# Score matmuls of the recurrent heads cut to the blocks that are used, on 64-column tiles, with a matching PSUM gather

A Trainium2 kernel in raw Bass, reviewed for correctness before it was run.

## The reference

~~~python
import jax, jax.numpy as jnp
from jax import lax
import numpy as np
D_MODEL = 2048
BATCH = 1
SEQ = 256
DEPTH = 1
CHUNK = 64
EPS = 1e-6
ATTN_HEADS = 16
ATTN_KV_HEADS = 2
ATTN_HEAD_DIM = 64
ATTN_GROUP = ATTN_HEADS // ATTN_KV_HEADS
ATTN_WIDTH = ATTN_HEADS * ATTN_HEAD_DIM
ATTN_KV_WIDTH = ATTN_KV_HEADS * ATTN_HEAD_DIM
WINDOW = 128
WINDOW_CHUNKS = WINDOW // CHUNK
HG_WIDTH = D_MODEL - ATTN_WIDTH
HG_EXPAND = 128
HG_HEADS = HG_WIDTH // HG_EXPAND
HG_KEY_DIM = HG_EXPAND
HG_VAL_DIM = HG_WIDTH // HG_HEADS
HG_KEY_WIDTH = HG_HEADS * HG_KEY_DIM
D_MIX = ATTN_WIDTH + HG_WIDTH
D_FF = 5632
CONV_WIDTH = 3
SPLIT_SIZES = (ATTN_WIDTH, ATTN_KV_WIDTH, ATTN_KV_WIDTH, HG_KEY_WIDTH, HG_KEY_WIDTH, HG_WIDTH, HG_WIDTH)
SPLIT_POINTS = tuple(int(s) for s in np.cumsum(SPLIT_SIZES)[:-1])
D_IN_PROJ = int(sum(SPLIT_SIZES))
kernel_name = "hybrid_swa_hgrn2_convffn"
def rms_norm(x, gain):
    xf = x.astype(jnp.float32)
    y = xf * lax.rsqrt(jnp.mean(xf * xf, axis=-1, keepdims=True) + EPS)
    return (y * gain.astype(jnp.float32)).astype(x.dtype)
def alibi_slopes(n_heads):
    return jnp.asarray(np.array([2.0 ** (-8.0 * (h + 1) / n_heads) for h in range(n_heads)], dtype=np.float32))
def sliding_window_attention(q, k, v, q_gain, k_gain, sinks):
    B, S = q.shape[0], q.shape[1]
    nc = S // CHUNK
    qc = rms_norm(q.reshape(B, nc, CHUNK, ATTN_KV_HEADS, ATTN_GROUP, ATTN_HEAD_DIM), q_gain)
    kc = rms_norm(k.reshape(B, nc, CHUNK, ATTN_KV_HEADS, ATTN_HEAD_DIM), k_gain)
    vc = v.reshape(B, nc, CHUNK, ATTN_KV_HEADS, ATTN_HEAD_DIM)
    def band(t):
        tp = jnp.pad(t, ((0, 0), (WINDOW_CHUNKS - 1, 0), (0, 0), (0, 0), (0, 0)))
        return jnp.concatenate([tp[:, j:j + nc] for j in range(WINDOW_CHUNKS)], axis=2)
    kb, vb = band(kc), band(vc)
    scores = jnp.einsum('bnqhgd,bnkhd->bnhgqk', qc, kb).astype(jnp.float32) * (ATTN_HEAD_DIM ** -0.5)
    chunk_idx = jnp.arange(nc)
    q_pos = chunk_idx[:, None] * CHUNK + jnp.arange(CHUNK)[None, :]
    k_pos = (chunk_idx[:, None] - (WINDOW_CHUNKS - 1)) * CHUNK + jnp.arange(WINDOW)[None, :]
    dist = jnp.abs(q_pos[:, :, None] - k_pos[:, None, :]).astype(jnp.float32)
    valid = k_pos >= 0
    slopes = alibi_slopes(ATTN_HEADS).reshape(ATTN_KV_HEADS, ATTN_GROUP)
    scores = scores - slopes[None, None, :, :, None, None] * dist[None, :, None, None, :, :]
    scores = jnp.where(valid[None, :, None, None, None, :], scores, -1e30)
    sink = jnp.broadcast_to(sinks.astype(jnp.float32).reshape(1, 1, ATTN_KV_HEADS, ATTN_GROUP, 1, 1),
                            scores.shape[:-1] + (1,))
    probs = jax.nn.softmax(jnp.concatenate([scores, sink], axis=-1), axis=-1)[..., :-1]
    out = jnp.einsum('bnhgqk,bnkhd->bnqhgd', probs.astype(vb.dtype), vb)
    return out.reshape(B, S, ATTN_WIDTH)
def hgrn2(q, f, i, g, lower_bound, norm_gain):
    B, S = q.shape[0], q.shape[1]
    nc = S // CHUNK
    out_dtype = q.dtype
    qf = jax.nn.silu(q.astype(jnp.float32))
    forget = lower_bound + (1.0 - lower_bound) * jax.nn.sigmoid(f.astype(jnp.float32))
    kf = 1.0 - forget
    log_f = jnp.log(forget)
    def to_chunks(t, d):
        return t.reshape(B, nc, CHUNK, HG_HEADS, d).transpose(1, 0, 3, 2, 4)
    xs = (to_chunks(qf, HG_KEY_DIM), to_chunks(kf, HG_KEY_DIM),
          to_chunks(log_f, HG_KEY_DIM), to_chunks(i.astype(jnp.float32), HG_VAL_DIM))
    causal = jnp.tril(jnp.ones((CHUNK, CHUNK), dtype=bool))
    def step(state, inp):
        q_c, k_c, lf_c, v_c = inp
        b = jnp.cumsum(lf_c, axis=-2)
        rel = b[..., :, None, :] - b[..., None, :, :]
        decay = jnp.exp(jnp.where(causal[:, :, None], rel, -jnp.inf))
        scores = jnp.einsum('bhtd,bhsd,bhtsd->bhts', q_c, k_c, decay)
        intra = jnp.einsum('bhts,bhsv->bhtv', scores, v_c)
        inter = jnp.einsum('bhtd,bhdv->bhtv', q_c * jnp.exp(b), state)
        b_last = b[..., -1:, :]
        new_state = (jnp.exp(b_last)[..., 0, :, None] * state
                     + jnp.einsum('bhsd,bhsv->bhdv', k_c * jnp.exp(b_last - b), v_c))
        return new_state, intra + inter
    state0 = jnp.zeros((B, HG_HEADS, HG_KEY_DIM, HG_VAL_DIM), jnp.float32)
    _, ys = lax.scan(step, state0, xs)
    o = ys.transpose(1, 0, 3, 2, 4).reshape(B, S, HG_HEADS, HG_VAL_DIM)
    o = rms_norm(o, norm_gain)
    o = o * jax.nn.silu(g.astype(jnp.float32)).reshape(B, S, HG_HEADS, HG_VAL_DIM)
    return o.reshape(B, S, HG_WIDTH).astype(out_dtype)
def conv_ffn(h, w_up, conv_w, conv_b, w_down):
    S = h.shape[1]
    u = h @ w_up
    up = jnp.pad(u, ((0, 0), (CONV_WIDTH - 1, 0), (0, 0)))
    u = sum(conv_w[j] * up[:, j:j + S] for j in range(CONV_WIDTH)) + conv_b
    a, b = jnp.split(u, 2, axis=-1)
    return (jax.nn.silu(a) * b) @ w_down
def setup_inputs(seed: int = 0) -> dict:
    key = jax.random.key(seed)
    ks = jax.random.split(key, 16)
    nrm = jax.random.normal
    return {
        "x": nrm(ks[0], (BATCH, SEQ, D_MODEL), jnp.float32),
        "attn_norm": 1.0 + 0.02 * nrm(ks[1], (DEPTH, D_MODEL), jnp.float32),
        "w_in": nrm(ks[2], (DEPTH, D_MODEL, D_IN_PROJ), jnp.float32) * D_MODEL ** -0.5,
        "q_norm": 1.0 + 0.02 * nrm(ks[3], (DEPTH, ATTN_HEAD_DIM), jnp.float32),
        "k_norm": 1.0 + 0.02 * nrm(ks[4], (DEPTH, ATTN_HEAD_DIM), jnp.float32),
        "attn_sinks": 0.5 * nrm(ks[5], (DEPTH, ATTN_HEADS), jnp.float32),
        "hg_lb_logits": 0.5 * nrm(ks[6], (DEPTH + 1, HG_KEY_WIDTH), jnp.float32),
        "hg_norm": 1.0 + 0.02 * nrm(ks[7], (DEPTH, HG_VAL_DIM), jnp.float32),
        "w_out": nrm(ks[8], (DEPTH, D_MIX, D_MODEL), jnp.float32) * D_MIX ** -0.5,
        "ffn_norm": 1.0 + 0.02 * nrm(ks[9], (DEPTH, D_MODEL), jnp.float32),
        "w_ffn_up": nrm(ks[10], (DEPTH, D_MODEL, 2 * D_FF), jnp.float32) * D_MODEL ** -0.5,
        "ffn_conv_w": nrm(ks[11], (DEPTH, CONV_WIDTH, 2 * D_FF), jnp.float32) * CONV_WIDTH ** -0.5,
        "ffn_conv_b": 0.01 * nrm(ks[12], (DEPTH, 2 * D_FF), jnp.float32),
        "w_ffn_down": nrm(ks[13], (DEPTH, D_FF, D_MODEL), jnp.float32) * D_FF ** -0.5,
    }
def reference(x, attn_norm, w_in, q_norm, k_norm, attn_sinks, hg_lb_logits, hg_norm, w_out,
              ffn_norm, w_ffn_up, ffn_conv_w, ffn_conv_b, w_ffn_down):
    lower_bounds = jnp.cumsum(jax.nn.softmax(hg_lb_logits.astype(jnp.float32), axis=0), axis=0)
    for l in range(DEPTH):
        h = rms_norm(x, attn_norm[l])
        p = h @ w_in[l]
        aq, ak, av, hq, hf, hi, hg = jnp.split(p, SPLIT_POINTS, axis=-1)
        attn_out = sliding_window_attention(aq, ak, av, q_norm[l], k_norm[l], attn_sinks[l])
        hg_out = hgrn2(hq, hf, hi, hg, lower_bounds[l], hg_norm[l])
        mix = jnp.concatenate([attn_out, hg_out], axis=-1)
        x = x + mix @ w_out[l]
        h = rms_norm(x, ffn_norm[l])
        x = x + conv_ffn(h, w_ffn_up[l], ffn_conv_w[l], ffn_conv_b[l], w_ffn_down[l])
    return x
_drawn_inputs = setup_inputs
def setup_inputs(seed=0):
    import zlib
    import numpy as np
    out = dict(_drawn_inputs(seed))
    spreads = {}
    factors = {'attn_norm': 3.967,
     'q_norm': 8.0,
     'k_norm': 8.0,
     'attn_sinks': 8.0,
     'hg_norm': 6.236,
     'ffn_norm': 11.593,
     'ffn_conv_b': 24.499}
    for name, (base, spread) in spreads.items():
        noise = np.random.default_rng([zlib.crc32(name.encode()), seed]).standard_normal(out[name].shape)
        drawn = base * np.exp(spread * noise) if base else spread * noise
        out[name] = __import__('jax').numpy.asarray(drawn.astype(out[name].dtype))
    for name, factor in factors.items():
        out[name] = (out[name] * factor).astype(out[name].dtype)
    return out
~~~

## The kernel before

This version passed the check below.

Parts that the change does not touch are left out, as marked.

~~~python
import concourse.bass as bass
from concourse import mybir
from contextlib import ExitStack
F32 = mybir.dt.float32
F32R = mybir.dt.float32r
I32 = mybir.dt.int32
ACT = mybir.ActivationFunctionType
ALU = mybir.AluOpType
AX = mybir.AxisListType.X
P = 128
D_MODEL, SEQ, CHUNK = 2048, 256, 64
EPS = 1e-6
HEADS, KV_HEADS, HEAD_DIM = 16, 2, 64
HG_HEADS, HG_DIM = 8, 128
D_FF, CONV = 5632, 3
KT = D_MODEL // P
KT_FF = D_FF // P
TT = SEQ // P
RING = 4
FREE = 1
BANK_PAIRS = 2
GC = 256
GT = 512
Q_GROUPS = HEADS * HEAD_DIM // GC
PAIRS = HG_HEADS // 2
COL_Q, COL_KV = 0, HEADS * HEAD_DIM
COL_HQ = COL_KV + 2 * KV_HEADS * HEAD_DIM
COL_HF = COL_HQ + HG_HEADS * HG_DIM
COL_HI = COL_HF + HG_HEADS * HG_DIM
COL_HG = COL_HI + HG_HEADS * HG_DIM
BLOCK = 4
LEVELS = [4, 8, 16, 32, 64]
MASKED_LEVELS = LEVELS[:-1]
NL = len(LEVELS)
HALF = P // 2
UP_GROUPS = D_FF // GC
OUT_GROUPS = D_MODEL // GT
NORM_ROUNDS = [(0, 0), (1, 0), (0, 1), (1, 1), (2, 0), (2, 1), (3, 0), (3, 1)]
NORM_ROUNDS_OF_UNIT = [3, 4, 6, 8]
Q_F0 = 1 + Q_GROUPS
QUADS_OUT = KT // 8
Q_OUT = Q_F0 + 4 * PAIRS
Q_UP = Q_OUT + QUADS_OUT * OUT_GROUPS
Q_DOWN = Q_UP + 2 * UP_GROUPS
DOWN_UNITS = KT_FF // 2
G_OUT = 0
G_UP = G_OUT + OUT_GROUPS
G_DOWN = G_UP + 2 * UP_GROUPS
KEYS = P + (SEQ - CHUNK)
FAR = -1e34
EXP_MAX = 2.0 ** 62
FORGET_MIN = 2.0 ** -63
def hybrid_layer(nc, x, attn_norm, w_in, q_norm, k_norm, sinks, lb_logits, hg_norm, w_out,
                 ffn_norm, w_up, conv_w, conv_b, w_down, out):
    ctx = ExitStack()
    with ctx:
        def sb(name, shape, dt=F32):
            return ctx.enter_context(nc.sbuf_tensor(name, shape, dt))
        def sem(name):
            return ctx.enter_context(nc.semaphore(name))
        xt = sb("xt", [P, TT, D_MODEL])
        hs = sb("hs", [P, KT, 2 * SEQ], F32R)
        raw = sb("raw", [P, RING, 1024])
        w_hi = sb("w_hi", [P, RING, 1024], F32R)
        w_lo = sb("w_lo", [P, RING, 1024], F32R)
        ident = sb("ident", [P, P])
        head_mean = sb("head_mean", [P, P])
        all_mean = sb("all_mean", [P, P])
        slopes = sb("slopes", [P, HEADS])
        sink = sb("sink", [P, HEADS])
        eps = sb("eps", [P, 1])
        rows = sb("rows", [P, 1 + 1 + CONV, P])
        N_SMALL = 2 * HG_HEADS + 3 + 2 * KT
        N_CONV = 2 * D_FF // P
        cols = sb("cols", [P, N_SMALL + (1 + CONV) * N_CONV])
        lb = sb("lb", [P, HG_HEADS])
        one_lb = sb("one_lb", [P, HG_HEADS])
        lb_t = sb("lb_t", [P, 4, HG_HEADS])
        q_gain = sb("q_gain", [P, 1])
        ss = sb("ss", [P, TT])
        ss_part = sb("ss_part", [P, TT, OUT_GROUPS])
        x_rms_row = sb("x_rms_row", [P, SEQ])
        K_GAIN = 2 * HG_HEADS + 1
        HG_GAIN = 2 * HG_HEADS + 2
        X_GAIN = [2 * HG_HEADS + 3, 2 * HG_HEADS + 3 + KT]
        C_BIAS = N_SMALL
        def conv_col(tap):
            return N_SMALL + (1 + tap) * N_CONV
        def region(name, size):
            sb(name, [P, size // 4])
            return [nc.sbuf_base - size, nc.sbuf_base]
        def sb_at(place, name, shape, dt=F32):
            size = 4
            for n in shape[1:]:
                size *= n
            start = place[0]
            place[0] += size
            place[0] += -place[0] % 32
            assert place[0] <= place[1], name
            return nc.alloc_sbuf_tensor_at(name, shape, dt, offset=start)
        small = region("small_region", 8448)
        place = list(small)
        level_mask = sb_at(place, "level_mask", [P, NL - 1, TT, HALF])
        block_mask = sb_at(place, "block_mask", [P, TT, P])
        tile_start = sb_at(place, "tile_start", [P, 2 * SEQ])
        dist = sb_at(place, "dist", [P, KEYS])
        place = list(small)
        U = sb_at(place, "U", [P, 2, SEQ + 2])
        C = sb_at(place, "C", [P, 2, 2, SEQ])
# ... lines 110 to 112 left out
        FE = sb_at(place, "FE", [P, 2, SEQ])
        setup_place = list(place)
        QE = sb_at(place, "QE", [P, 2, SEQ])
        GE = sb_at(place, "GE", [P, 2, SEQ])
        IE = sb_at(place, "IE", [P, 2, SEQ])
        V = sb_at(place, "V", [P, 2, TT, P])
        SG = sb_at(place, "SG", [P, 2 * SEQ])
        SQ = sb_at(place, "SQ", [P, 2 * SEQ])
        RS = sb_at(place, "RS", [P, 2 * SEQ])
        ST = sb_at(place, "ST", [P, 2, 3, P])
        shared = list(place)
        K = sb_at(place, "K", [P, 2, SEQ])
        LF = sb_at(place, "LF", [P, 2 * SEQ])
        B = sb_at(place, "B", [P, 2 * SEQ])
        XK = sb_at(place, "XK", [P, NL, 2 * SEQ])
        attention_place = list(place)
        QB = sb_at(place, "QB", [P, 2 * SEQ])
        KB = sb_at(place, "KB", [P, 2 * SEQ])
        twice_centre = sb_at(place, "twice_centre", [P, 2 * SEQ // BLOCK])
        E = sb_at(place, "E", [P, NL + 1, 2, 2 * SEQ // 2])
        place = list(setup_place)
        SM = sb_at(place, "SM", [P, 8, P])
        mask_work = sb_at(place, "mask_work", [P, NL, P])
        place = list(attention_place)
        kz = sb_at(place, "kz", [P, KV_HEADS * 2, SEQ])
        vt = sb_at(place, "vt", [P, 3, P])
        QN = sb_at(place, "QN", [P, 2, SEQ])
        PR = sb_at(place, "PR", [P, 4, KEYS])
# ... lines 141 to 143 left out
        PT = sb_at(place, "PT", [P, 2, 2, 2, 2, P])
# ... lines 145 to 151 left out
        bank = [ctx.enter_context(nc.psum_tensor(f"bank{i}", [P, 512], F32)) for i in range(8)]
# ... lines 153 to 187 left out
        centre_made = sem("centre_made")
        i_copied, i_transposed, v_made, levels_made, st_written, st_turn, st_made = (
            sem("i_copied"), sem("i_transposed"), sem("v_made"), sem("levels_made"),
            sem("st_written"), sem("st_turn"), sem("st_made"))
        o_made, o_squared, o_mean, o_ln, o_rs = (
# ... lines 193 to 214 left out
        CROSS, WITHIN = slice(P, 2 * P), 2 * P
        def level_columns(l):
            return l // 4, (l % 4) * P
        def halves(ap, width):
# ... lines 219 to 222 left out
        def _(sp):
# ... lines 224 to 230 left out
            for i in range(2):
                c = slice(i * HEAD_DIM, (i + 1) * HEAD_DIM)
                sp.dma_start(rows[2 * HG_HEADS:2 * HG_HEADS + 1, 0, c], q_norm).then_inc(small_loaded, 16)
                sp.dma_start(rows[K_GAIN:K_GAIN + 1, 0, c], k_norm).then_inc(small_loaded, 16)
# ... lines 235 to 274 left out
        def _(pool):
# ... lines 276 to 299 left out
            pool.wait_ge(x_transposed, 2 * KT // 4)
            pool.memset(XK[:, :, :], 0.0).then_inc(xk_cleared, 1)
        @block.scalar
        def _(act):
# ... lines 304 to 318 left out
            def h_hi_round(which, k, t, n, out_b):
                act.wait_ge(x_transposed, n + 1)
                for i in range(4):
                    col = X_GAIN[which] + 4 * k + i
                    last = act.activation(hs[:, 4 * k + i, t * P:(t + 1) * P], out_b[:, i * P:(i + 1) * P],
                                          ACT.Identity, scale=cols[:, col:col + 1])
                last.then_inc(h_hi, 1)
            for t in range(TT):
                act.wait_ge(x_loaded[t], 16)
# ... lines 328 to 434 left out
            def i_slot(j, quad):
                sigmoid_exp(j * 3 + 1, bank_q, quad - 1)
                make_hi(quad + 1, 0)
                act.wait_ge(exponents_made, j * 2 + 2)
                act.activation(E[:, NL, 1, :].rearrange("p (h t) -> p h t", h=2),
                               halves(B[:, :], P)[1], ACT.Exp)
                act.activation(E[:, 4:NL, :, :], E[:, 4:NL, :, :], ACT.Exp)
                act.activation(E[:, NL, 0, :], E[:, NL, 0, :], ACT.Exp)
                act.activation(KB[:, :], QB[:, :], ACT.Exp, scale=-0.5)
                act.activation(QB[:, :], QB[:, :], ACT.Exp, scale=0.5).then_inc(decays_made, 1)
                sigmoid_rest(j * 3 + 1)
                for i in range(1, RING):
# ... lines 447 to 456 left out
            def f_slot_of_next(j, quad):
# ... lines 458 to 470 left out
                act.copy(mix[:, bass.ds(j * 2 + KT // 2, 2), 0:SEQ],
                         RS[:, :].rearrange("p (a t) -> p a t", a=2)).then_inc(hg_hi, 1)
            q_slot(0, Q_F0 + 1, attention_ends=True)
            with act.Fori(0, PAIRS - 1) as j:
                i_slot(j, j * 4 + Q_F0 + 2)
# ... lines 476 to 481 left out
            def second_norm(n):
                act.wait_ge(groups_evacuated, G_OUT + n + 1 + BANK_PAIRS)
                c = slice(n * GT, (n + 1) * GT)
                for t in range(TT):
                    act.activation(squares[:, t, c], xt[:, t, c], ACT.Square,
# ... lines 487 to 545 left out
            for n in range(OUT_GROUPS):
                for u in range(n * DOWN_UNITS, (n + 1) * DOWN_UNITS):
                    if u >= 2 * RING:
                        make_hi(Q_DOWN + u // RING, u % RING)
                    if n and u == n * DOWN_UNITS + 2 * RING:
                        store(n - 1)
            c = slice((OUT_GROUPS - 1) * GT, OUT_GROUPS * GT)
            for t in range(TT):
                act.wait_ge(last_added, t + 1)
# ... lines 555 to 557 left out
        def _(dve):
# ... lines 559 to 571 left out
            def h_lo_round(which, k, t, n, out_b):
                dve.wait_ge(h_hi, n + 1)
                for i in range(4):
                    col = X_GAIN[which] + 4 * k + i
                    tokens = slice(t * P, (t + 1) * P)
                    last = dve.scalar_tensor_tensor(hs[:, 4 * k + i, SEQ + t * P:SEQ + (t + 1) * P],
                                                    out_b[:, i * P:(i + 1) * P], cols[:, col:col + 1],
                                                    hs[:, 4 * k + i, tokens].bitcast(F32),
                                                    ALU.mult, ALU.subtract)
                last.then_inc(h_lo, 1)
            dve.memset(head_mean[:, :], 0.0).then_inc(mask_step, 1)
            dve.wait_ge(mask_step, 1)
            for h in range(2):
                s = slice(h * HEAD_DIM, (h + 1) * HEAD_DIM)
                dve.memset(head_mean[s, s], 1.0 / HEAD_DIM)
            for t in range(TT):
                dve.wait_ge(x_rs, t + 1)
                for k in range(KT // 4):
                    c = slice(k * GT, (k + 1) * GT)
                    dve.tensor_scalar(squares[:, t, c], xt[:, t, c], ss[:, t:t + 1], None, ALU.mult)\
                        .then_inc(x_scaled, 1)
# ... lines 593 to 633 left out
            for l, w in enumerate(MASKED_LEVELS):
                dve.tensor_scalar(mask_work[:, l, :], SM[:, 0, :], float(w), None, ALU.is_ge)
            dve.tensor_scalar(mask_work[:, NL - 1, :], ints[:, 2, :], 0.0, None, ALU.is_ge).then_inc(mask_step, 1)
            dve.wait_ge(mask_step, 5)
            for l, w in enumerate(MASKED_LEVELS):
                dve.scalar_tensor_tensor(mask_work[:, l, :], SM[:, 0, :], 2.0 * w,
                                         mask_work[:, l, :], ALU.is_lt, ALU.mult)
            for t in range(TT):
                dve.scalar_tensor_tensor(block_mask[:, t, :], SM[:, 0, :], float(BLOCK),
                                         mask_work[:, NL - 1, :], ALU.is_lt, ALU.mult)
            first, second = slice(0, CHUNK), slice(CHUNK, P)
            dve.memset(dist[first, CHUNK:P], FAR)
            dve.memset(dist[first, P + 2 * CHUNK:P + 3 * CHUNK], FAR)
            dve.memset(dist[second, P:P + CHUNK], FAR).then_inc(mask_step, 1)
            dve.wait_ge(mask_step, 6)
            for l, w in enumerate(MASKED_LEVELS):
                _, work_right = halves(mask_work[:, l, :], w)
                _, before_right = halves(SM[:, 4, :], w)
                for t in range(TT):
                    last = dve.tensor_tensor(level_mask[:, l, t, :].rearrange("p (n w) -> p n w", w=w),
                                             work_right, before_right, ALU.mult)
            last.then_inc(masks_made, 1)
            for half in range(2):
                dve.memset(kz[(1 - half) * HEAD_DIM:(2 - half) * HEAD_DIM, half::2, :], 0.0)\
# ... lines 658 to 740 left out
            def scale_k(l):
                w = LEVELS[l]
                k_left, _ = halves(K[:, :, :].rearrange("p a t -> p (a t)"), w)
                x_left, _ = halves(XK[:, l, :], w)
                return dve.tensor_tensor(x_left, k_left, E[:, l, 0, :].rearrange("p (n w) -> p n w", w=w),
                                         ALU.mult)
# ... lines 747 to 750 left out
                return dve.tensor_tensor(e, q_right, e, ALU.mult)
            def q_slot(j, quad, attention_ends=False):
                clamp(j * 3)
                make_lo(quad + 1, 0)
                dve.wait_ge(forget_scaled, j * 2 + 2)
                fe = FE[:, :, :].rearrange("p a t -> p (a t)")
                dve.tensor_scalar(fe, fe, FORGET_MIN, None, ALU.max).then_inc(forget_made, 1)
                dve.wait_ge(forget_made, j + 1)
                dve.tensor_scalar(K[:, :, :].rearrange("p a t -> p (a t)"), fe, -1.0, 1.0,
                                  ALU.mult, ALU.add).then_inc(k_made, 1)
                make_lo(quad + 1, 1)
                if attention_ends:
                    att_mix_lo(Q_GROUPS - 1)
                dve.wait_ge(log_made, j + 1)
                dve.tensor_tensor_scan(B[:, :], tile_start[:, :], LF[:, :], 0.0, ALU.mult, ALU.add)\
                    .then_inc(sum_made, 1)
                make_lo(quad + 1, 2)
                dve.wait_ge(sum_made, j + 1)
                for l in range(4):
                    left_exponents(l)
                    last = right_exponents(l)
                last.then_inc(exponents_made, 1)
                make_lo(quad + 1, 3)
                in_blocks = B[:, :].rearrange("p (n w) -> p n w", w=BLOCK)
                centre = twice_centre[:, :].rearrange("p (n w) -> p n w", w=1)
                dve.tensor_tensor(centre, in_blocks[:, :, 1:2], in_blocks[:, :, 2:3], ALU.add)\
                    .then_inc(centre_made, 1)
                for l in range(4, NL):
                    left_exponents(l)
                    right_exponents(l)
                left_exponents(NL)
                dve.wait_ge(centre_made, j + 1)
                dve.scalar_tensor_tensor(QB[:, :].rearrange("p (n w) -> p n w", w=BLOCK), in_blocks, 2.0,
                                         centre.broadcast_to([P, 2 * SEQ // BLOCK, BLOCK]),
                                         ALU.mult, ALU.subtract).then_inc(exponents_made, 1)
            def i_slot(j, quad):
                clamp(j * 3 + 1)
                dve.wait_ge(xk_cleared, 1)
                make_lo(quad + 1, 0)
                dve.wait_ge(decays_made, j * 2 + 1)
                for l in range(4):
                    scale_k(l)
                dve.wait_ge(sg_made, j * 3 + 2)
                q = QE[:, :, :].rearrange("p a t -> p (a t)")
                dve.tensor_tensor(q, bank_q[:, :], SG[:, :], ALU.mult).then_inc(silu_q, 1)
                make_lo(quad + 1, 1)
                dve.wait_ge(decays_made, j * 2 + 2)
                for l in range(4, NL):
                    scale_k(l)
                dve.tensor_tensor(E[:, NL, 0, :].rearrange("p (h t) -> p h t", h=2), K[:, :, 0:P],
                                  E[:, NL, 0, :].rearrange("p (h t) -> p h t", h=2), ALU.mult)
                dve.tensor_tensor(KB[:, :], K[:, :, :].rearrange("p a t -> p (a t)"), KB[:, :], ALU.mult)
                make_lo(quad + 1, 2)
                dve.wait_ge(silu_q, j + 1)
                for l in range(NL + 1):
                    scale_q(l)
                dve.tensor_tensor(QB[:, :], q, QB[:, :], ALU.mult).then_inc(q_scaled, 1)
                make_lo(quad + 1, 3)
            def gather_scores(j, h):
                n = j * 2 + h
                dve.wait_ge(levels_made, n + 1)
                st = ST[:, h, 0:TT, :].rearrange("p t c -> p (t c)")
                banks = bank_scores[h]
                b, at = level_columns(NL - 1)
                _, st_right = halves(st, HALF)
                dve.tensor_copy(st_right, banks[b][:, at:at + P].rearrange("p (t c) -> p t c", t=TT))\
                    .then_inc(st_written, 1)
                dve.tensor_copy(ST[:, h, TT, :], banks[1][:, CROSS])
                for l, w in enumerate(MASKED_LEVELS):
                    b, at = level_columns(l)
                    _, st_right = halves(st, w)
                    dve.wait_ge(st_written, n * NL + l + 1)
                    dve.sem_inc(st_turn, 1)
                    dve.copy_predicated(
                        st_right,
                        level_mask[:, l, :, :].rearrange("p t c -> p (t c)").bitcast(I32)
                        .rearrange("p (n w) -> p n w", w=w),
                        banks[b][:, at:at + P].rearrange("p (n w) -> p n w", w=w)).then_inc(st_written, 1)
                dve.wait_ge(st_written, (n + 1) * NL)
                dve.sem_inc(st_turn, 1)
                dve.copy_predicated(st, block_mask[:, :, :].rearrange("p t c -> p (t c)").bitcast(I32),
                                    banks[1][:, WITHIN:WITHIN + TT * P]).then_inc(st_made, 1)
            def g_slot(j, quad):
                make_lo(quad + 1, 0)
                make_lo(quad + 1, 1)
                gather_scores(j, 0)
                make_lo(quad + 1, 2)
                gather_scores(j, 1)
                make_lo(quad + 1, 3)
            def f_slot_of_next(j, quad):
                clamp(j * 3 + 2)
                make_lo(quad + 1, 0)
                dve.wait_ge(sg_made, j * 3 + 3)
                ge = GE[:, :, :].rearrange("p a t -> p (a t)")
                dve.tensor_tensor(ge, bank_g[:, :], SG[:, :], ALU.mult).then_inc(silu_g, 1)
                make_lo(quad + 1, 1)
                dve.wait_ge(o_rs, j + 1)
                dve.tensor_tensor(SQ[:, :], RS[:, :], bank_o[:, :], ALU.mult).then_inc(o_normed, 1)
                dve.wait_ge(o_normed, j + 1 + FREE)
                dve.scalar_tensor_tensor(RS[:, :], SQ[:, :], cols[:, HG_GAIN:HG_GAIN + 1], ge,
                                         ALU.mult, ALU.mult).then_inc(o_gated, 1)
                make_lo(quad + 1, 2)
                make_lo(quad + 1, 3)
                dve.wait_ge(hg_hi, j + 1)
                rows_of = bass.ds(j * 2 + KT // 2, 2)
                dve.tensor_tensor(mix[:, rows_of, SEQ:2 * SEQ],
                                  RS[:, :].rearrange("p (a t) -> p a t", a=2),
                                  mix[:, rows_of, 0:SEQ].bitcast(F32), ALU.subtract).then_inc(hg_lo, 1)
            q_slot(0, Q_F0 + 1, attention_ends=True)
            with dve.Fori(0, PAIRS - 1) as j:
                i_slot(j, j * 4 + Q_F0 + 2)
                g_slot(j, j * 4 + Q_F0 + 3)
                f_slot_of_next(j, j * 4 + Q_F0 + 4)
                q_slot(j + 1, j * 4 + Q_F0 + 5)
            i_slot(PAIRS - 1, Q_OUT - 2)
            g_slot(PAIRS - 1, Q_OUT - 1)
            f_slot_of_next(PAIRS - 1, Q_OUT)
            def add_to_x(group, units, n):
                dve.wait_ge(units_used, units + RING)
                c = bass.ds(n * GT, GT)
                for t in range(TT):
                    last = dve.tensor_tensor(xt[:, t, c], xt[:, t, c], pair_of(group)[t][:, :], ALU.add)
                last.then_inc(groups_evacuated, 1)
            def second_norm(n):
                for t in range(TT):
                    h_lo_round(1, n, t, (KT // 4 + n) * TT + t, bank[4 + t])
            for i in range(RING):
                make_lo(Q_OUT + 2, i)
            for n in range(1, OUT_GROUPS):
                add_to_x(G_OUT + n - 1, (Q_OUT + n * QUADS_OUT) * RING, n - 1)
                make_lo(Q_OUT + 2 * n + 1, 0)
# ... lines 882 to 929 left out
            for n in range(OUT_GROUPS):
                for u in range(n * DOWN_UNITS, (n + 1) * DOWN_UNITS):
                    if u >= 2 * RING:
                        make_lo(Q_DOWN + u // RING, u % RING)
                    if n and u == n * DOWN_UNITS + RING - 1:
                        add_to_x(G_DOWN + n - 1, Q_DOWN * RING + n * DOWN_UNITS, n - 1)
            c = slice((OUT_GROUPS - 1) * GT, OUT_GROUPS * GT)
            for t in range(TT):
                if t == 0:
# ... lines 939 to 944 left out
        def _(pe):
            def transpose(dst, src, n=P):
                return pe.transpose(dst, src, ident[0:n, 0:n])
            def norm_round(n):
# ... lines 949 to 952 left out
                for i in range(4):
                    last = transpose(bank[4 + n % 4][:, i * P:(i + 1) * P],
                                     squares[:, t, (4 * k + i) * P:(4 * k + i + 1) * P])
                last.then_inc(x_transposed, 1)
            def second_norm(n):
                pe.wait_ge(groups_evacuated, G_OUT + n + 1 + BANK_PAIRS)
                if n:
                    pe.wait_ge(h_lo, (KT // 4 + n) * TT)
                for t in range(TT):
                    for i in range(4):
                        last = transpose(bank[4 + t][:, i * P:(i + 1) * P],
                                         xt[:, t, (4 * n + i) * P:(4 * n + i + 1) * P])
                    last.then_inc(x_transposed, 1)
            def unit_channels(quad, i, group):
                pe.wait_ge(units_split, quad * RING + i + 1 + RING)
                banks = pair_of(group)
                for k in range(4):
                    for b in range(2):
                        c = slice(k * GC + b * P, k * GC + (b + 1) * P)
                        x_k = hs[:, 4 * i + k, :]
                        pe.matmul(banks[b][:, :], w_hi[:, i, c], x_k, start=(i == 0 and k == 0), stop=False)
                        last = pe.matmul(banks[b][:, 0:SEQ], w_lo[:, i, c], x_k[:, 0:SEQ], start=False,
                                         stop=(i == RING - 1 and k == 3))
                last.then_inc(units_used, 1)
            def unit_w_in(quad, i, dst):
                pe.wait_ge(units_split, quad * RING + i + 1 + RING)
                for k in range(4):
                    x_hi, x_lo = hs[:, 4 * i + k, 0:SEQ], hs[:, 4 * i + k, SEQ:2 * SEQ]
                    for b in range(2):
                        c = slice(k * GC + b * P, k * GC + (b + 1) * P)
                        o = dst[:, b * SEQ:(b + 1) * SEQ]
                        pe.matmul(o, w_hi[:, i, c], x_hi, start=(i == 0 and k == 0 and b == 0), stop=False,
                                  skip_group_check=True)
                        pe.matmul(o, w_hi[:, i, c], x_lo, start=False, stop=False, skip_group_check=True)
                        last = pe.matmul(o, w_lo[:, i, c], x_hi, start=False,
                                         stop=(i == RING - 1 and k == 3), skip_group_check=True)
                last.then_inc(units_used, 1)
            def unit_tokens(quad, i, group, src, k0, k_all, signal_first_tile=False):
                pe.wait_ge(units_split, quad * RING + i + 1 + RING)
                banks = pair_of(group)
                for t in range(TT):
                    for k in range(2):
                        hi, lo = w_hi[:, i, k * GT:(k + 1) * GT], w_lo[:, i, k * GT:(k + 1) * GT]
                        x_hi = src[:, k0 + k, t * P:(t + 1) * P]
                        x_lo = src[:, k0 + k, SEQ + t * P:SEQ + (t + 1) * P]
                        pe.matmul(banks[t][:, :], x_hi, hi, start=(k0 + k == 0), stop=False)
                        pe.matmul(banks[t][:, :], x_hi, lo, start=False, stop=False)
                        last = pe.matmul(banks[t][:, :], x_lo, hi, start=False, stop=(k0 + k == k_all - 1))
                    if t == 0 and signal_first_tile:
                        last.then_inc(first_tile_done, 1)
                last.then_inc(units_used, 1)
            pe.wait_ge(pool_done, 1)
            norm_round(0)
# ... lines 1006 to 1009 left out
            for i in range(RING):
                pe.wait_ge(h_lo, NORM_ROUNDS_OF_UNIT[i])
                unit_w_in(0, i, bank[0])
                if i == 0:
# ... lines 1014 to 1016 left out
                    for c in range(1 + CONV):
                        at = N_SMALL + c * N_CONV
                        last = transpose(bank[3][:, at:at + N_CONV], rows[0:N_CONV, 1 + c, :], N_CONV)
                    last.then_inc(rows_transposed, 1)
            unit_w_in(1, 0, bank[1])
            pe.wait_ge(att_squared, 1)
            pe.matmul(bank[7][:, 0:SEQ], head_mean[:, :], SQ[:, 0:SEQ], start=True, stop=True)\
                .then_inc(att_mean, 1)
            pe.wait_ge(v_copied, 1)
# ... lines 1026 to 1030 left out
            def scores(g, pair):
                kv = g // (Q_GROUPS // KV_HEADS)
                if g * 2 + pair:
                    pe.wait_ge(biased, g * 4 + 2 * pair)
                rows_of = [slice(half * HEAD_DIM, (half + 1) * HEAD_DIM) for half in range(2)]
                for half in range(2):
                    r = rows_of[half]
                    pe.matmul(bank_s[half][:, 0:P], QN[r, pair, 0:P], kz[r, kv * 2 + half, 0:P],
                              start=True, stop=True)
                for half in range(2):
                    r = rows_of[half]
                    pe.matmul(bank_s[half][:, P:KEYS], QN[r, pair, P:2 * P], kz[r, kv * 2 + half, CHUNK:SEQ],
                              start=True, stop=True).then_inc(scores_made, 1)
            def turn_p(g, h):
                n = g * 4 + h
                out_b = bank_p[h % 2]
                pe.wait_ge(p_scaled, n + 1)
                if n >= 2:
                    pe.wait_ge(pt_made, n - 1)
                transpose(out_b[:, 0:P], PR[:, h, 0:P])
                transpose(out_b[:, P:2 * P], PR[:, h, P:2 * P])
                transpose(out_b[0:CHUNK, 2 * P:3 * P], PR[:, h, 2 * P:KEYS]).then_inc(p_transposed, 1)
            def times_v(g):
                pe.wait_ge(pt_made, g * 4 + 4)
                if g:
                    pe.wait_ge(att_lo, g)
                kv = g // (Q_GROUPS // KV_HEADS)
                c = slice(kv * HEAD_DIM, (kv + 1) * HEAD_DIM)
                o = [bank_o_att[half * HEAD_DIM:(half + 1) * HEAD_DIM, :]
                     .rearrange("p (a t q) -> p a t q", a=2, t=TT) for half in range(2)]
                for half in range(2):
                    pe.matmul(o[half][:, :, 0, :], vt[:, 0, c], PT[:, g % 2, 0, half, :, :], start=True, stop=True)
                for half in range(2):
                    pe.matmul(o[half][:, :, 1, :], vt[:, 1, c], PT[:, g % 2, 1, half, :, :], start=True, stop=False)
                for half in range(2):
                    last = pe.matmul(o[half][:, :, 1, CHUNK:P], vt[:, 2, c], PT_tail[:, g % 2, half, :, :],
                                     start=False, stop=True)
                last.then_inc(pv_made, 1)
            def attention(g, quad):
                dst = bank[quad % 2]
                pe.wait_ge(qk_normed, g + 1)
                unit_w_in(quad, 0, dst)
                pe.wait_ge(att_squared, g + 2)
                pe.matmul(bank_m[:, :], head_mean[:, :], SQ[:, :], start=True, stop=True)\
                    .then_inc(att_mean, 1)
                if g:
                    turn_p(g - 1, 2)
                    turn_p(g - 1, 3)
                unit_w_in(quad, 1, dst)
                pe.wait_ge(qk_normed, g + 2)
                pe.wait_ge(kz_made, 6)
                scores(g, 0)
                if g:
                    times_v(g - 1)
                unit_w_in(quad, 2, dst)
                pe.wait_ge(vt_made, 1)
                pe.wait_ge(tails_cleared, 1)
                scores(g, 1)
                unit_w_in(quad, 3, dst)
                turn_p(g, 0)
                turn_p(g, 1)
            for g in range(Q_GROUPS):
                attention(g, g + 2)
            def q_slot(quad):
                for i in range(RING):
                    unit_w_in(quad, i, bank_q)
            def i_slot(j, quad):
                pe.wait_ge(sg_exp, j * 3 + 1)
                for i in range(RING):
                    unit_w_in(quad, i, bank_i)
            def head_scores(h):
                banks = bank_scores[h]
                for t in range(TT):
                    c = slice(h * SEQ + t * P, h * SEQ + (t + 1) * P)
                    right = slice((h * TT + t) * HALF, (h * TT + t + 1) * HALF)
                    for l in range(NL):
                        b, at = level_columns(l)
                        at += t * HALF
                        pe.matmul(banks[b][:, at:at + HALF], XK[:, l, c], E[:, l, 1, right], start=True, stop=True)
                    pe.matmul(banks[1][:, WITHIN + t * P:WITHIN + (t + 1) * P], KB[:, c], QB[:, c],
                              start=True, stop=True)
                tile = slice(h * P, (h + 1) * P)
                pe.matmul(banks[1][:, CROSS], E[:, NL, 0, tile], E[:, NL, 1, tile], start=True, stop=True)\
                    .then_inc(levels_made, 1)
            def g_slot(j, quad):
                pe.wait_ge(silu_q, j + 1)
                unit_w_in(quad, 0, bank_g)
                pe.wait_ge(o_normed, j + FREE)
                pe.wait_ge(i_copied, j + 1)
                for h in range(2):
                    for t in range(TT):
                        last = transpose(bank_v[:, (h * TT + t) * P:(h * TT + t + 1) * P],
                                         IE[:, h, t * P:(t + 1) * P])
                last.then_inc(i_transposed, 1)
                unit_w_in(quad, 1, bank_g)
                pe.wait_ge(q_scaled, j + 1)
                head_scores(0)
                unit_w_in(quad, 2, bank_g)
                pe.wait_ge(v_made, j + 1)
                head_scores(1)
                unit_w_in(quad, 3, bank_g)
            def output(j):
                pe.wait_ge(st_made, j * 2 + 2 + FREE)
                for h in range(2):
                    o = h * SEQ
                    pe.matmul(bank_o[:, o:o + P], V[:, h, 0, :], ST[:, h, 0, :], start=True, stop=True)
                    pe.matmul(bank_o[:, o + P:o + SEQ], V[:, h, 0, :], ST[:, h, 2, :], start=True, stop=False)
                    last = pe.matmul(bank_o[:, o + P:o + SEQ], V[:, h, 1, :], ST[:, h, 1, :],
                                     start=False, stop=True)
                last.then_inc(o_made, 1)
            def output_mean(j):
                pe.wait_ge(o_squared, j + 1)
                pe.matmul(bank_mean[:, :], all_mean[:, :], SQ[:, :], start=True, stop=True)\
                    .then_inc(o_mean, 1)
            def f_slot_of_next(j, quad):
                unit_w_in(quad, 0, bank_f)
                output(j)
                unit_w_in(quad, 1, bank_f)
                output_mean(j)
                unit_w_in(quad, 2, bank_f)
                unit_w_in(quad, 3, bank_f)
            pe.wait_ge(qk_normed, 1 + Q_GROUPS)
            unit_w_in(Q_F0 + 1, 0, bank_q)
            turn_p(Q_GROUPS - 1, 2)
            turn_p(Q_GROUPS - 1, 3)
            unit_w_in(Q_F0 + 1, 1, bank_q)
            times_v(Q_GROUPS - 1)
            unit_w_in(Q_F0 + 1, 2, bank_q)
            unit_w_in(Q_F0 + 1, 3, bank_q)
            with pe.Fori(0, PAIRS - 1) as j:
                i_slot(j, j * 4 + Q_F0 + 2)
                g_slot(j, j * 4 + Q_F0 + 3)
                f_slot_of_next(j, j * 4 + Q_F0 + 4)
                pe.wait_ge(silu_g, j + 1)
                q_slot(j * 4 + Q_F0 + 5)
            i_slot(PAIRS - 1, Q_OUT - 2)
            g_slot(PAIRS - 1, Q_OUT - 1)
            pe.wait_ge(att_lo, Q_GROUPS)
            pe.wait_ge(st_made, 2 * PAIRS - 1 + FREE)
            for n in range(OUT_GROUPS):
                pe.wait_ge(groups_evacuated, G_OUT + n + 1)
                for u in range(KT // 2):
                    if n == 0 and 2 * u >= KT // 2:
                        pe.wait_ge(hg_lo, u - KT // 4 + 1)
                    unit_tokens(Q_OUT + n * QUADS_OUT + u // RING, u % RING, G_OUT + n, mix, 2 * u, KT)
                    if n == 0 and u == 0:
                        output(PAIRS - 1)
                    if n == 0 and u == 1:
                        output_mean(PAIRS - 1)
# ... lines 1180 to 1188 left out
            for i in range(RING):
                unit_channels(Q_UP + 1, i, G_UP + 1)
                if i == 0:
                    pe.wait_ge(x_diag, TT)
                    pe.matmul(bank[6][:, 0:SEQ], all_mean[:, :],
                              rms_diag[:, :, :].rearrange("p t c -> p (t c)"),
                              start=True, stop=True).then_inc(row_spread, 1)
            with pe.Fori(1, UP_GROUPS) as g:
                for ab in range(2):
# ... lines 1198 to 1209 left out
_INS = ["x", "attn_norm", "w_in", "q_norm", "k_norm", "attn_sinks", "hg_lb_logits", "hg_norm", "w_out",
        "ffn_norm", "w_ffn_up", "ffn_conv_w", "ffn_conv_b", "w_ffn_down"]
_LAYER = {"w_in", "w_out", "w_ffn_up", "ffn_conv_w", "w_ffn_down"}
def kernel(**inputs):
# ... lines 1214 to 1219 left out
    for name in _INS:
# ... lines 1221 to 1224 left out
        args.append(nc.dram_tensor(f"in_{name}_dram", a.shape, _mybir.dt.from_np(a.dtype),
                                   kind="ExternalInput").ap())
    out = nc.dram_tensor("out_dram", (SEQ, D_MODEL), _mybir.dt.float32, kind="ExternalOutput").ap()
# ... lines 1228 to 1231 left out
~~~

## The change

Within a 128-token tile, the masked levels and the within-block term use only scores whose key and query lie in the same 64-token half, and the widest level uses only keys of the first half. The change computes just those blocks. Each masked level and the within-block term become two matmuls on the two 64-column tiles of the PE array, which can overlap, and the widest level becomes one matmul of 64 keys by 64 queries. The gather copies only the first 64 partitions of the widest level and takes the rest through its existing masks.

~~~diff
--- before.py
+++ after.py
@@ -34,8 +34,9 @@
 NL = len(LEVELS)
 HALF = P // 2
 UP_GROUPS = D_FF // GC
 OUT_GROUPS = D_MODEL // GT
+COLUMN_TILES = [slice(0, HALF), slice(HALF, P)]
 NORM_ROUNDS = [(0, 0), (1, 0), (0, 1), (1, 1), (2, 0), (2, 1), (3, 0), (3, 1)]
 NORM_ROUNDS_OF_UNIT = [3, 4, 6, 8]
 Q_F0 = 1 + Q_GROUPS
 QUADS_OUT = KT // 8
@@ -812,9 +813,9 @@
                 st = ST[:, h, 0:TT, :].rearrange("p t c -> p (t c)")
                 banks = bank_scores[h]
                 b, at = level_columns(NL - 1)
                 _, st_right = halves(st, HALF)
-                dve.tensor_copy(st_right, banks[b][:, at:at + P].rearrange("p (t c) -> p t c", t=TT))\
+                dve.tensor_copy(st_right[0:HALF], banks[b][0:HALF, at:at + P].rearrange("p (t c) -> p t c", t=TT))\
                     .then_inc(st_written, 1)
                 dve.tensor_copy(ST[:, h, TT, :], banks[1][:, CROSS])
                 for l, w in enumerate(MASKED_LEVELS):
                     b, at = level_columns(l)
@@ -1099,20 +1100,29 @@
                 for i in range(RING):
                     unit_w_in(quad, i, bank_i)
             def head_scores(h):
                 banks = bank_scores[h]
+                tile = slice(h * P, (h + 1) * P)
+                pe.matmul(banks[1][:, CROSS], E[:, NL, 0, tile], E[:, NL, 1, tile], start=True, stop=True)
                 for t in range(TT):
-                    c = slice(h * SEQ + t * P, h * SEQ + (t + 1) * P)
-                    right = slice((h * TT + t) * HALF, (h * TT + t + 1) * HALF)
-                    for l in range(NL):
+                    token, right = h * SEQ + t * P, (h * TT + t) * HALF
+                    b, at = level_columns(NL - 1)
+                    at += t * HALF
+                    pe.matmul(banks[b][0:HALF, at:at + HALF], XK[:, NL - 1, token:token + HALF],
+                              E[:, NL - 1, 1, right:right + HALF], start=True, stop=True)
+                    for l in range(NL - 1):
                         b, at = level_columns(l)
                         at += t * HALF
-                        pe.matmul(banks[b][:, at:at + HALF], XK[:, l, c], E[:, l, 1, right], start=True, stop=True)
-                    pe.matmul(banks[1][:, WITHIN + t * P:WITHIN + (t + 1) * P], KB[:, c], QB[:, c],
-                              start=True, stop=True)
-                tile = slice(h * P, (h + 1) * P)
-                pe.matmul(banks[1][:, CROSS], E[:, NL, 0, tile], E[:, NL, 1, tile], start=True, stop=True)\
-                    .then_inc(levels_made, 1)
+                        for s in COLUMN_TILES:
+                            q = slice(s.start // 2, s.stop // 2)
+                            pe.matmul(banks[b][s, at + q.start:at + q.stop],
+                                      XK[:, l, token + s.start:token + s.stop],
+                                      E[:, l, 1, right + q.start:right + q.stop], start=True, stop=True)
+                    at = WITHIN + t * P
+                    for s in COLUMN_TILES:
+                        last = pe.matmul(banks[1][s, at + s.start:at + s.stop], KB[:, token + s.start:token + s.stop],
+                                         QB[:, token + s.start:token + s.stop], start=True, stop=True)
+                last.then_inc(levels_made, 1)
             def g_slot(j, quad):
                 pe.wait_ge(silu_q, j + 1)
                 unit_w_in(quad, 0, bank_g)
                 pe.wait_ge(o_normed, j + FREE)
~~~

## The check

The check is the build for the chip, then a run in the instruction-level simulator with its race detector on. The run must end, and the outputs must be finite and agree with the reference within bounds. The ways it can end:

A. it passes
B. a data race: two accesses to the same memory (SBUF, PSUM or DRAM) that nothing orders, a PSUM bank conflict among them
C. a semaphore race: a wait that different increments can meet, or an increment or clear that is not ordered with a wait and can change what the wait sees
D. deadlock or hang: instructions wait on each other for ever, whether the build finds the cycle, the simulator stops, or the run times out
E. NaN or inf turns up in an output or on the way
F. wrong values: finite, but they differ from the reference by more than the check allows
G. a read of memory that was never written or still holds another tile's data, or an access out of bounds
H. the build refuses the kernel: no space, an operand or instruction that the hardware rules do not allow, or a check of the builder such as low-precision accumulation
I. the chip stops the program with an error

## The review, before the run

**Index arithmetic.** `LEVELS` is 4 to 64 and `level_columns` puts l = 0..3 in bank 0 of the pair and l = 4 at column 0 of bank 1.
- For w ≤ 32, each 64 tokens contain 32 right tokens. Right queries 0:32 therefore belong to tokens 0:64, and 32:64 to tokens 64:128. `q = slice(s.start // 2, s.stop // 2)` gives exactly this.
- Each masked level pairs left and right halves of one 2w block, with 2w ≤ 64. The within mask stays inside blocks of 4. No masked entry lies off the diagonal 64-blocks.
- At w = 64 the left tokens are `token:token + HALF`. The output `banks[b][0:HALF, at:at + HALF]` matches the copy's `(t c)` view. Both copy operands are [64, 2, 64] and start at partition 0.

**Column tiles.** `times_v` already writes fp32 products to partitions 64:128 of a bank with K = 128 and M = 64, so the builder accepts the form. The row tile is always the full 128, so the row-tile bank collision does not arise.

**PSUM bits.** Every matmul here has `start=True, stop=True`. The Trainium skill's PSUM page says a first matmul clears bits over its bank and quadrants but not the data. Nothing accumulates in these banks, so moving `CROSS` to the front is harmless.

**Completion.** `levels_made` now rides on the matmul of the second column tile, t = 1. It is still the last PE instruction of `head_scores`. The skill's TensorE page says matmuls start and end in program order, so one increment on the last tile is sound. `times_v` signals `pv_made` the same way across two column tiles.

**Counts.** There is one `levels_made` per head. Each gather makes one copy and four predicated increments of `st_written`, which is `NL` = 5, as before. `st_made` is unchanged.

**Races.** The new writes are a subset of the old ones in the same banks. `output(j)` waits for `st_made` at `j * 2 + 2 + FREE`, so PE cannot reach the next trip's scores before both gathers end. Reads of XK, E, KB and QB still precede `levels_made`.

**Stale PSUM.** `copy_predicated` still reads all 128 partitions, including off-diagonal blocks that nothing writes now.
- They hold what attention or an earlier phase left. Older PE writes are ordered by PE order and `levels_made`.
- The masks are zero there, so the values are not taken, even if NaN.
- Some columns may never have been written: attention scores fill only `KEYS` = 320 columns of a bank, and the bank aliases are not shown. This would matter only if the simulator objects to an unselected NaN input.

**Least trusted place: ST[64:128, h, t, 64:128].** Previously the full-height copy wrote zeros there on every trip, because the right half of `XK` is cleared and gives zero products. Now only masked entries of that quarter are written, while `output` multiplies all of `ST[:, h, 0, :]` and `ST[:, h, 1, :]`. The entries with key after query must already be zero.
- Query columns 0:64 had the same need before: no copy covers their unmasked entries. A clear of ST must therefore exist in the lines left out.
- If it covers whole tiles, zeros persist, because every trip writes the same masked positions.
- If it covers only columns 0:64, the quarter holds NaN.
- `ST` lies ahead of `shared`, so the K, LF, B and XK storage and the attention buffers placed after it do not overlap it. `SM` and `mask_work` need 6656 bytes from `setup_place` and end inside V.
- A clear of the whole buffer, like `pool.memset(XK[:, :, :], 0.0)`, is the likeliest form, and restricting the copy to `0:HALF` fits one.

**Numerics.** Every selected score is the same 128-term product as before.

Chances: A 0.76, B 0.02, C 0.01, D 0.01, E 0.10, F 0.02, G 0.05, H 0.02, I 0.01.

Forecast: A

## The result

The version read memory that it had not written, or went out of bounds.

~~~text
RuntimeError: Attempt to read data for psum tensor bank2 (id: 3) accessed memory that's partially uninitialized
~~~

## The repair

A later version passed the same check. Against the failing version:

~~~diff
--- before.py
+++ after.py
@@ -574,18 +574,20 @@
                 dve.wait_ge(h_hi, n + 1)
                 for i in range(4):
                     col = X_GAIN[which] + 4 * k + i
                     tokens = slice(t * P, (t + 1) * P)
                     last = dve.scalar_tensor_tensor(hs[:, 4 * k + i, SEQ + t * P:SEQ + (t + 1) * P],
                                                     out_b[:, i * P:(i + 1) * P], cols[:, col:col + 1],
                                                     hs[:, 4 * k + i, tokens].bitcast(F32),
                                                     ALU.mult, ALU.subtract)
                 last.then_inc(h_lo, 1)
+            for b in (2, 3):
+                dve.memset(bank[b][:, KEYS:], 0.0)
             dve.memset(head_mean[:, :], 0.0).then_inc(mask_step, 1)
             dve.wait_ge(mask_step, 1)
             for h in range(2):
                 s = slice(h * HEAD_DIM, (h + 1) * HEAD_DIM)
                 dve.memset(head_mean[s, s], 1.0 / HEAD_DIM)
             for t in range(TT):
                 dve.wait_ge(x_rs, t + 1)
                 for k in range(KT // 4):
                     c = slice(k * GT, (k + 1) * GT)
~~~

## Why

**The fault.** The change makes PE write only the blocks that are used, but the masked gathers still read whole column ranges on all 128 partitions.

Before, each level wrote `banks[b][:, at:at + HALF]` and the within-block term wrote `banks[1][:, WITHIN + t * P:WITHIN + (t + 1) * P]`. Four levels filled 4 × 128 = 512 columns of the first bank. The widest level, `CROSS` and the within-block term filled 128 + 128 + 256 = 512 columns of the second. Every byte read had been written for that head.

Now the loop over `COLUMN_TILES` writes `banks[b][s, at + q.start:at + q.stop]`, which is two diagonal blocks. The reads of `banks[b][:, at:at + P]` and `banks[1][:, WITHIN:WITHIN + TT * P]` in the two `copy_predicated` calls are unchanged. The off-diagonal blocks they cover are no longer written by `head_scores`, so they hold whatever the physical bank held before.

**Why bank2.** In the printed code, banks 0 and 1 are filled to 512 columns by `unit_w_in`, and banks 4 to 7 by `bank[4 + n % 4][:, i * P:(i + 1) * P]`. No printed line that names bank 2 or bank 3 fills it before the gathers; aliases such as `bank_q` are left out. The attention scores write `bank_s[half][:, 0:P]` and `[:, P:KEYS]`, with `KEYS` = 128 + 192 = 320. That `bank_s` is banks 2 and 3 is inferred; the repair's `bank[b][:, KEYS:]` for `b in (2, 3)` fits it. Columns 320:512 were then never fully written.

**Which read.** The aliases of `bank_scores` are left out, so there are two cases.
- If bank 2 is the first bank of a pair, levels 0 and 1 read columns 0:256, which attention wrote. Level 2 reads 256:384. At t = 1, `at` = 320: PE writes partitions 0:64 at 320:352 and 64:128 at 352:384. The two other blocks were never written.
- If bank 2 is the second bank, the final masked copy reads 256:512. Among others, partitions 0:64 at 320:384 were never written.

Either way the first gather that touches bank 2 fails, in trip j = 0. Both `tensor_copy` reads cover fully written blocks and are not the cause. The tool refuses the read over the instruction's access pattern, although the mask would drop those elements.

**The repair.** `dve.memset(bank[b][:, KEYS:], 0.0)` near the head of the DVE program writes columns 320:512 of both banks once. Attention writes columns 0:320 of them, so no byte of the two banks is unwritten when the gathers run. Both added lines belong to the cure, and nothing else was changed.

It should not alter any result. The gathers still read stale off-diagonal bytes on every trip, and the masks still discard them. It makes those bytes initialised; it does not make them current. Narrowing the gathers to the two diagonal blocks would remove the stale reads, at the price of more instructions (not run).

The accumulate bits play no part: every matmul in `head_scores` has `start=True, stop=True`.

**Not settled.** Which of the two `copy_predicated` calls raised the message, and for which head, is not shown.

## On a chip

Probably only the checker objects: the unwritten blocks pair tokens of different 64-token halves, where the masks are zero as far as the printed mask lines show, and the repair leaves the same stale reads in place. The Trainium skill's PSUM page says that PSUM data persists across executes and NEFFs, so a chip would read old bytes there and `copy_predicated` would drop them. No chip run is shown.

## The review in hindsight

The review named the cause and chose another letter. Under stale PSUM it said that `copy_predicated` "still reads all 128 partitions, including off-diagonal blocks that nothing writes now", and that attention fills only 320 columns of a bank. It then set the point aside: "This would matter only if the simulator objects to an unselected NaN input." Giving G only 0.05 took it as likely that a predicate which discards an element also excuses reading it. A read is checked over its access pattern, and this one includes bytes never written.

The step before it, "They hold what attention or an earlier phase left", was not counted bank by bank. The printed code allows most of the count; aliases such as `bank_q` are left out. Banks 0 and 1 are filled by `unit_w_in` and banks 4 to 7 by the norm rounds. Bank 3 gets transposes only up to column 51 + 4 × 88 = 403. No printed line that names bank 2 fills it before the gathers. Two banks are therefore suspect even without the aliases, and two pairs of score banks need four.

The place it trusted least, `ST[64:128, h, t, 64:128]`, was not at fault: the repaired version passes with no change to ST. Its index arithmetic, semaphore counts and PSUM bits stand, since the repair touches none of them.

## What to carry to other kernels

When a change narrows what a producer writes, list every reader of the old extent and narrow it too, or check for each byte still read that the last earlier write, through the same tensor, is ordered before the read and that its old value is finite and reaches no result. In this check a predicated copy counts as reading its whole source pattern; the mask protects the result, not the read. For PSUM, count per physical bank which columns and partitions any earlier phase filled, because "some earlier phase wrote it" may hold for six banks and fail for two.
